# A change to a kernel

A Trainium2 kernel in Tile. Each change is traced through the code before it is run; then its result is given, and at the end why.

## The inputs

From the reference program:

~~~python
D_MODEL = 1024
BATCH = 1
SEQ = 1024
DEPTH = 2
DEC_BATCH = 8
DEC_SEQ = 1
PAST_LEN = 1024
PAGE_SIZE = 128
N_A_LAYERS = DEPTH // 2
N_B_LAYERS = DEPTH - N_A_LAYERS
MIX_WIDTH = D_MODEL
XATTN_HEADS = 4
XATTN_WIDTH = MIX_WIDTH // 4
XATTN_HEAD_DIM = XATTN_WIDTH // XATTN_HEADS
N_MEM = 256
HGRN_WIDTH = MIX_WIDTH - XATTN_WIDTH
HGRN_HEAD_DIM = 128
HGRN_HEADS = HGRN_WIDTH // HGRN_HEAD_DIM
HGRN_CHUNK = 64
SWA_HEAD_DIM = 64
SWA_WIDTH = MIX_WIDTH - XATTN_WIDTH
SWA_HEADS = SWA_WIDTH // SWA_HEAD_DIM
SWA_KV_HEADS = 4
SWA_GROUP = SWA_HEADS // SWA_KV_HEADS
SWA_KV_WIDTH = SWA_KV_HEADS * SWA_HEAD_DIM
WINDOW = 128
ROPE_THETA = 10000.0
D_FF = 4 * D_MODEL
EPS = 1e-6
kernel_name = 'yoco_hgrn2_swa_sink_memxattn_step'
_drawn_inputs = setup_inputs
def setup_inputs(seed: int = 0) -> dict:
    key = jax.random.key(seed)
    ks = iter(jax.random.split(key, 32))
    def nrm(shape, scale):
        return jax.random.normal(next(ks), shape, jnp.float32) * scale
    def gain(shape):
        return 1.0 + 0.05 * jax.random.normal(next(ks), shape, jnp.float32)
    mem_shape_c = (DEPTH, DEC_BATCH, N_MEM, XATTN_HEADS, XATTN_HEAD_DIM)
    swa_shape_c = (DEC_BATCH, WINDOW, SWA_KV_HEADS, SWA_HEAD_DIM)
    return {
        'x_prompt': nrm((BATCH, SEQ, D_MODEL), 1.0),
        'x_sample': nrm((DEC_BATCH, DEC_SEQ, D_MODEL), 1.0),
        'cache_mem_k': nrm(mem_shape_c, 1.0),
        'cache_mem_v': nrm(mem_shape_c, 1.0),
        'state_hgrn': nrm((N_A_LAYERS, DEC_BATCH, HGRN_HEADS, HGRN_HEAD_DIM, HGRN_HEAD_DIM), 0.5),
        'state_swa_k': nrm(swa_shape_c, 1.0),
        'state_swa_v': nrm(swa_shape_c, 1.0),
        'mem_prompt': nrm((BATCH, N_MEM, D_MODEL), 1.0),
        'mem_norm': gain((DEPTH, D_MODEL)),
        'w_mem_kv': nrm((DEPTH, D_MODEL, 2 * XATTN_WIDTH), D_MODEL ** -0.5),
        'w_in_a': nrm((N_A_LAYERS, D_MODEL, 4 * HGRN_WIDTH + XATTN_WIDTH), D_MODEL ** -0.5),
        'lb_logits': nrm((N_A_LAYERS, HGRN_WIDTH), 1.0),
        'hgrn_norm': gain((N_A_LAYERS, HGRN_WIDTH)),
        'w_in_b': nrm((N_B_LAYERS, D_MODEL, SWA_WIDTH + XATTN_WIDTH), D_MODEL ** -0.5),
        'sinks': nrm((N_B_LAYERS, SWA_HEADS), 0.5),
        'kv_norm': gain((D_MODEL,)),
        'w_kv': nrm((D_MODEL, 2 * SWA_KV_WIDTH), D_MODEL ** -0.5),
        'w_out': nrm((DEPTH, MIX_WIDTH, D_MODEL), MIX_WIDTH ** -0.5),
        'norm_pre_mix': gain((DEPTH, D_MODEL)),
        'norm_post_mix': gain((DEPTH, D_MODEL)),
        'norm_pre_mlp': gain((DEPTH, D_MODEL)),
        'norm_post_mlp': gain((DEPTH, D_MODEL)),
        'w_up': nrm((DEPTH, D_MODEL, D_FF), D_MODEL ** -0.5),
        'w_down': nrm((DEPTH, D_FF, D_MODEL), D_FF ** -0.5),
    }
def setup_inputs(seed=0):
    import zlib
    import numpy as np
    out = dict(_drawn_inputs(seed))
    spreads = {}
    factors = {'sinks': 8.0}
    for name, (base, spread) in spreads.items():
        noise = np.random.default_rng([zlib.crc32(name.encode()), seed]).standard_normal(out[name].shape)
        drawn = base * np.exp(spread * noise) if base else spread * noise
        out[name] = __import__('jax').numpy.asarray(drawn.astype(out[name].dtype))
    for name, factor in factors.items():
        out[name] = (out[name] * factor).astype(out[name].dtype)
    return out
~~~

## The kernel

This version passes the check below. Parts that the changes do not touch are left out, as marked.

~~~python
from contextlib import ExitStack
import numpy as np
import concourse.bass as bass
import concourse.tile as tile
from concourse import mybir
from concourse._compat import with_exitstack
F32 = mybir.dt.float32
F32R = mybir.dt.float32r
U8 = mybir.dt.uint8
AF = mybir.ActivationFunctionType
ALU = mybir.AluOpType
AX = mybir.AxisListType
P = 128
D = 1024
KT = D // P
NP_ = 1024
NS = 8
N = NP_ + NS
CH = 344
NCH = 3
# ... lines 21 to 26 left out
def trunk_kernel(ctx, tc, xT, memT, wia, wib, wkk, wkv, wmk, wo, wu, wd, cmk, cmv, sth, ssk, ssv,
                 gains, sinkb, sinkc, cosd, sind, identd, lvmd, swmd,
                 yT, mko, mvo, hpo, kpo, vpo, hso, kso, vso):
    nc = tc.nc
    V, A, T, G, S = nc.vector, nc.scalar, nc.tensor, nc.gpsimd, nc.sync
    uid = [0]
    def nm(s):
        uid[0] += 1
        return f"{s}_{uid[0]}"
    cpool = ctx.enter_context(tc.tile_pool(name="cpool", bufs=1))
    wpool = ctx.enter_context(tc.tile_pool(name="wpool", bufs=1))
# ... lines 38 to 40 left out
    BUFS = {"k": 6, "q": 4, "c": 4, "r": 3, "p": 3, "t": 2, "s": 2, "ct": 5, "sm": 12, "s8": 4,
            "mv": 1, "ph": 1, "cqs": 2, "sq8": 1, "msk": 1, "kn": 1, "kn2": 1}
    def slot(tag, shape=(P, N), dt=F32):
        return spool.tile(list(shape), dt, tag=tag, name=nm(tag), bufs=BUFS[tag])
# ... lines 45 to 57 left out
    def f32(ap):
        return ap.bitcast(F32)
    def tt(eng, out, a, b, op):
        return eng.tensor_tensor(out, a, b, op=op)
# ... lines 62 to 67 left out
    def cs(c):
        return slice(c * CH, (c + 1) * CH)
    def weave(*streams):
        todo = []
        for i, st in enumerate(streams):
            fs, a, b = st if isinstance(st, tuple) else (st, 0.0, 1.0)
            todo += [(a + (b - a) * (j + 0.5) / len(fs), i, j, f) for j, f in enumerate(fs)]
        for *_, f in sorted(todo, key=lambda t: t[:3]):
# ... lines 76 to 79 left out
    G.memset(ones, 1.0)
    eps = const([P, 1], "eps")
    G.memset(eps, EPS)
# ... lines 83 to 95 left out
    vsd = dram([NH, NS, P], "vsd")
    vnd = dram([NS, 256], "vnd")
# ... lines 98 to 109 left out
    def rstd_tok(*accs, square=None):
        st = slot("sm", (P, 4))[:RB]
        ps = psum("ax")
        for i in range(4):
            for n, acc in enumerate(accs):
# ... lines 115 to 120 left out
        A.activation(st, src, AF.Sqrt, bias=eps[:RB], scale=1.0 / D)
# ... lines 122 to 133 left out
    def rstd_cols(R, c, eighth, whole=None):
# ... lines 135 to 138 left out
        sl = slice(bl[0], bl[-1] + 1)
        if whole is not None:
            if c == NCH - 1:
# ... lines 142 to 152 left out
    def split(src, hi, lo, lo_eng):
        A.copy(hi, src)
        tt(lo_eng, lo, src, f32(hi), ALU.subtract)
    def split_gain(src, g, hi, lo):
        A.activation(hi, src, AF.Copy, scale=g)
        V.scalar_tensor_tensor(lo, src, g, f32(hi), op0=ALU.mult, op1=ALU.subtract)
    last_load = [None]
    def load_w(src, tags=None, n=None):
        raw = wpool.tile([P, D], F32, tag="wr", name=nm("wr"), bufs=2)
        if n is None:
            last_load[0] = S.dma_start(raw, src)
        else:
            raw = raw[:, :n * 256]
            S.dma_start(raw.rearrange("p (m f) -> p m f", m=n), src)
        if tags is None:
            w = wpool.tile([P, 2, D], F32R, tag="ws", name=nm("ws"), bufs=3)
# ... lines 169 to 173 left out
        split(raw, hi, lo, G)
# ... lines 175 to 179 left out
    def fold_w(i):
        src, base, nk = FOLDED[i]
        raw, hi, lo = slot("t", (P, D)), slot("s", (P, D), F32R), slot("s", (P, D), F32R)
        S.dma_start(raw, src)
        r = raw.rearrange("p (k f) -> p k f", k=nk)
        tt(G, r, r, gn[:, base:base + nk].unsqueeze(2).to_broadcast([P, nk, D // nk]), ALU.mult)
        split(raw, hi, lo, G)
        for j, t in enumerate((hi, lo)):
            S.dma_start(wfd[i, j], f32(t))
    def load_folded(i, tags=None):
        if tags is None:
            w = wpool.tile([P, 2, D], F32R, tag="ws", name=nm("ws"), bufs=3)
            hi, lo = w[:, 0], w[:, 1]
        else:
            hi, lo = (slot(t, (P, D), F32R) for t in tags)
        for j, t in enumerate((hi, lo)):
            S.dma_start(f32(t), wfd[i, j])
        return hi, lo
# ... lines 198 to 201 left out
    def dense_chunk(w, c, evac, ks=range(KT)):
        ps = psum("dn")[:, :CH]
        ks = list(ks)
        for i, k in enumerate(ks):
            mm3(ps, w[0][:, k * P:(k + 1) * P], w[1][:, k * P:(k + 1) * P], X[:, k, 0, cs(c)], X[:, k, 1, cs(c)],
                i == 0, i == len(ks) - 1)
        evac(c, ps)
    def dense(w, evac, **kw):
        for c in range(NCH):
            dense_chunk(w, c, evac, **kw)
    def mem_load():
        mt = [slot("s", (P, 4, 256)) for _ in range(2)]
# ... lines 214 to 216 left out
    def mem_norm(mt):
        sq = [slot("t", (P, 4, 256)) for _ in range(2)]
# ... lines 219 to 227 left out
    def mem_kv(l, mt, r, out):
        box = {"ps": [psum("ac") for _ in range(2)]}
        def part(kk):
            if kk % 2 == 0:
                box["x"] = xm = [slot("p", (P, 4, 256), F32R) for _ in range(2)]
                for k in range(4):
# ... lines 234 to 236 left out
                    split(t, xm[0][:, k], xm[1][:, k], G)
# ... lines 238 to 243 left out
        def last():
            kvt = slot("s" if l else "k", (P, 2, 512))
            for t in range(2):
                A.copy(kvt[:, t], box["ps"][t])
            S.dma_start(mko[l].rearrange("t p f -> p t f"), kvt[:, :, :256])
            S.dma_start(mvo[l].rearrange("t p f -> p t f"), kvt[:, :, 256:])
            k2 = [slot("k", (P, 4, 256), F32R) for _ in range(2)]
            for p in range(2):
# ... lines 252 to 254 left out
                for e in range(2):
                    src = ps[e * 64:e * 64 + 64, :256]
                    for d in range(2):
                        A.copy(k2[0][d * 64:d * 64 + 64, 2 * p + e], src)
                    for d in range(2):
                        tt(V, k2[1][d * 64:d * 64 + 64, 2 * p + e], src,
                           f32(k2[0][e * 64:e * 64 + 64, 2 * p + e]), ALU.subtract)
            if l == 0:
                mv = slot("mv", (P, 2, 256))
                V.tensor_copy(mv, kvt[:, :, 256:])
                out.extend([k2, mv])
# ... lines 266 to 270 left out
    def cq_pair(w, p, cqs, R):
        qs = [slot("q", (P, NP_), F32R) for _ in range(2)]
        def evac(c, ps):
            lim = CH if c < 2 else NP_ - 2 * CH
            dst = slice(c * CH, c * CH + lim)
            for e in range(2):
                q = qs[e]
                hi, lo = slice(e * 64, e * 64 + 64), slice(64 - e * 64, 128 - e * 64)
                A.copy(q[hi, dst], ps[hi, :lim])
                tt(V, q[lo, dst], ps[hi, :lim], f32(q[hi, dst]), ALU.subtract)
            if c == 2:
                tt(V, cqs[:, p], ps[:, lim:], R[:, -NS:], ALU.mult)
        return qs, w, evac
    class Group:
        def __init__(self, e, box, s1, vsrc, dst, first=False):
# ... lines 286 to 291 left out
        def s2(self):
            self.PT = slot("t", (P, 2, 512))
            for kb in range(2):
# ... lines 295 to 298 left out
                (A.copy if kb else V.tensor_copy)(self.PT[:, kb, js[0] * P:], ps[:, js[0] * P:])
# ... lines 300 to 313 left out
        def s4(self):
# ... lines 315 to 320 left out
            A.copy(o[:, 1], ps)
            S.dma_start(self.dst, o[:, 1])
    def group_steps(gs):
        n = len(gs)
        def step(i):
# ... lines 326 to 329 left out
            yield
# ... lines 331 to 335 left out
        for i in range(-1, n + 2):
            g = step(i)
            out += [lambda g=g: next(g, None)] * 2
        return out
    def run_groups(gs, fill):
        for i, f in enumerate(group_steps(gs)):
            f()
            if i % 2 == 0:
                for f in fill.get(i // 2 - 1, ()):
                    f()
    def mem_groups(p, qs, k2, mv, r8):
        gs = []
        for hf in range(2):
            box = {}
            for e in range(2):
                h = 2 * p + e
                def s1(Pm, den, hf=hf, e=e, h=h):
                    mx = slot("sm", (P, 4))
                    for qq in range(2):
                        ps = psum("ax")
                        for u in range(2):
                            i = hf * 4 + qq * 2 + u
                            o = ps[:, u * 256:(u + 1) * 256]
                            ql = qs[e][:, i * P:(i + 1) * P]
# ... lines 360 to 369 left out
                gs.append(Group(e, box, s1, lambda j, kb, h=h: mv[:, kb, h * 64:h * 64 + 64],
                                mixs[6 + p][:, hf * 512:(hf + 1) * 512]))
        return gs
    def mem_sample(l, cqs, qtag, ktag):
        box = {}
# ... lines 375 to 377 left out
        def start():
            qz = box["q"] = slot(qtag, (P, 576))
            G.memset(qz, 0.0)
            qv = qz[:, :544].rearrange("p (b r) -> p b r", r=68)
            for p in range(2):
                for e in range(2):
                    ro = slice(e * 64, e * 64 + 64)
                    V.tensor_copy(qv[ro, :, p * 34 + e], cqs[ro, p])
# ... lines 386 to 394 left out
        def softmax():
# ... lines 396 to 403 left out
            pz = [chunk_tile(288) for _ in range(2)]
            ps = psum("ax")
            for kb in range(2):
                G.memset(pz[kb], 0.0)
# ... lines 408 to 421 left out
        def out():
# ... lines 423 to 425 left out
            for p in range(2):
                T.transpose(ps[:, p * 32:(p + 1) * 32], avs[:, p * P:(p + 1) * P], ident[:32, :32])
                so = slot("s8", (P, NS))
                for e in range(2):
                    ro = slice(e * 64, e * 64 + 64)
                    V.tensor_copy(so[ro], ps[ro, p * 32:(p + 1) * 32].rearrange("p (b h) -> p h b", h=4)[:, 2 * p + e])
                S.dma_start(mixs[6 + p][:, NP_:], so)
# ... lines 433 to 436 left out
    def lower_bound():
        z = gn[:, G_LB:G_LB + NH]
        e, t = slot("sm", (P, NH)), slot("sm", (P, NH))
        tt(V, e, z, z, ALU.subtract)
# ... lines 441 to 443 left out
        tt(V, lb, e, e, ALU.subtract)
# ... lines 445 to 458 left out
    def proj_f(h, box, R):
        def step(c):
# ... lines 461 to 463 left out
            dense_chunk(w, c, ev)
        return [lambda c=c: step(c) for c in range(NCH)]
# ... lines 466 to 471 left out
    def proj_v(h, box, R):
        def step(c):
# ... lines 474 to 476 left out
            dense_chunk(w, c, ev)
        return [lambda c=c: step(c) for c in range(NCH)]
    def proj_vt(h, box):
        def step(b):
# ... lines 481 to 484 left out
            if b == 2:
                vs = chunk_tile(P)[:NS]
                T.transpose(ps[:NS, :P], vT[:, NP_:], ident)
                V.tensor_copy(vs, ps[:NS, :P])
# ... lines 489 to 493 left out
            A.copy(box["vt"][:, 4 * b:4 * b + 4].rearrange("p c v -> p (c v)"), ps)
        return [lambda b=b: step(b) for b in range(3)]
    def proj_silu(i, box, name, R):
        def step(c):
# ... lines 498 to 504 left out
            dense_chunk(box[name + "w"], c, ev)
        return [lambda c=c: step(c) for c in range(NCH)]
    def proj_smp(h, box, smp):
        def step():
            for i, n in enumerate("fkqg"):
                V.tensor_copy(smp[:, h, i], box[n][:, NP_:])
        return [step]
    def hgrn_head(h, lvm, box, put):
        st = {}
        def tree():
            Tw = st["Tw"] = slot("r")
            Tm = st["T"] = [box["f"][:, :NP_]]
            off = 0
            for lv in range(7):
                n = NP_ >> (lv + 1)
# ... lines 520 to 522 left out
                Tm.append(d)
# ... lines 524 to 531 left out
        def gather(lv):
            m = 1 << lv
            e = early_keys(lv).rearrange("p (a b s t) -> p a b s t", a=4, s=2, t=m)
            for d in range(2):
                A.copy(e[:, :, :, d], blocks(box["k"][:, :NP_], m, 64 // m)[:, :, d, :, d])
        def diag(hf):
# ... lines 538 to 545 left out
            sl = slice(hf * 512, hf * 512 + 512)
            tt(V, q[:, sl], q[:, sl], f[:, sl], ALU.mult)
        def level(lv):
# ... lines 549 to 555 left out
            qv, kv, tv = blocks(q[:, :NP_], m, nb), blocks(k[:, :NP_], m, nb), blocks(st["T"][lv], 1, nb)
            for d in range(2):
# ... lines 558 to 561 left out
                tt(G, o, o, tv[:, :, d, :, late].to_broadcast([P, 4, nb, m]), ALU.mult)
# ... lines 563 to 569 left out
        def keys():
            k = box["k"]
            kt = st["kt"]
            for hf in range(2):
# ... lines 574 to 577 left out
                A.copy(kt[:, 4 * hf:4 * hf + 4].rearrange("p c v -> p (c v)"), ps)
# ... lines 579 to 614 left out
        def gated(hf):
# ... lines 616 to 619 left out
            sl = slice(hf * 512, hf * 512 + 512)
            V.scalar_tensor_tensor(g[:, sl], pt, gain(G_HG, h), g[:, sl], op0=ALU.mult, op1=ALU.mult)
            put(h, sl, g[:, sl])
        return ([tree, lambda: diag(0), lambda: diag(1)] + [lambda lv=lv: level(lv) for lv in range(7)]
                + [keys, lambda: state(0), lambda: state(1), lambda: values(0), lambda: values(1),
                   lambda: gated(0), lambda: gated(1)])
    def hgrn_sample(h, smp, osb):
        box = {}
        def load():
            box["s"], box["v"] = slot("s", (P, NS, P)), slot("s", (P, NS, P))
            load_late(box["s"], sth[:, h].rearrange("b k v -> k b v"))
            S.dma_start(box["v"].rearrange("p b v -> p (b v)"),
                        vsd[h:h + 1].rearrange("o b v -> o (b v)").to_broadcast([P, NS * P]))
        def state():
            ss, vb = box["s"], box["v"]
            tt(V, ss, ss, smp[:, h, 0].unsqueeze(2).to_broadcast([P, NS, P]), ALU.mult)
            tt(G, vb, vb, smp[:, h, 1].unsqueeze(2).to_broadcast([P, NS, P]), ALU.mult)
            tt(V, ss, ss, vb, ALU.add)
            S.dma_start(hso[:, h].rearrange("b k v -> k b v"), ss)
        def out():
            ps = psum("ax")
            for b in range(NS):
                T.matmul(ps[:, b:b + 1], box["s"][:, b], smp[:, h, 2, b:b + 1], start=True, stop=True)
            V.tensor_copy(osb[:, h], ps[:, :NS])
        return [load, state, out]
    def hgrn_sample_out(h0, h1, smp, osb):
        n = (h1 - h0) * NS
# ... lines 647 to 649 left out
        for h in range(h0, h1):
            V.scalar_tensor_tensor(osb[:, h], osb[:, h], gain(G_HG, h), r[:, (h - h0) * NS:(h - h0 + 1) * NS],
# ... lines 652 to 663 left out
    u2 = const([RB, NCH, 4], "u2")
    u4 = const([RB, NCH, 4], "u4")
    def post_norm(Y, c, acc, gpost, hsrc, hdst, nxt, scaled):
        hts, box = [], {}
        def stat():
            for i, n in enumerate((3, 3, 2)):
                ht = slot("s" if i < 2 else "t", (P, 3, CH))
                S.dma_start(ht[:, :n], hsrc[3 * i:3 * i + n, :, cs(c)].rearrange("k p t -> p k t"))
                hts.append(ht)
# ... lines 673 to 678 left out
        def step(k):
            y, h = Y[k][:, cs(c)], hts[k // 3][:, k % 3]
            V.scalar_tensor_tensor(y, y, gain(gpost, k), box["r"], op0=ALU.mult, op1=ALU.mult)
            tt(V if k % 4 == 3 else G, y, y, h, ALU.add)
# ... lines 683 to 686 left out
            if k % 4:
                a = hts[0][:, 0] if k < 4 else hts[1][:, 1]
                tt(V if k < 4 else G, a, a, h, ALU.add)
            hi, lo = X[:, k, 0, cs(c)], X[:, k, 1, cs(c)]
            if scaled:
                split(y, hi, lo, G if k % 4 == 1 else V)
# ... lines 693 to 703 left out
        def next_b():
            if nxt is not None and scaled:
                A.copy(nxt[:, cs(c)], bcast(box["n"]))
        bg.extend([stat, stat_b] + [lambda k=k: step(k) for k in range(KT)] + [stat_next, next_b])
# ... lines 708 to 712 left out
    def out_early(l, box):
        box["Y"] = Y = []
        def load(c):
            ts = []
            for g in (EARLY[:3], EARLY[3:]):
                t = slot("k", (P, 3, CH))
                for i, k in enumerate(g):
                    S.dma_start(t[:, i], mixs[k][:, cs(c)])
                ts.append((g, t))
            for g, t in ts:
                for i, k in enumerate(g):
                    split(t[:, i], X[:, k, 0, cs(c)], X[:, k, 1, cs(c)], G if i == 2 else V)
        def tile(m, c):
            if c == 0:
                Y.append(slot("k"))
                box["w"] = load_w(wo[l, m])
            dense_chunk(box["w"], c, lambda c, ps: A.copy(Y[m][:, cs(c)], ps), ks=EARLY)
        return [lambda c=c: load(c) for c in range(NCH)], [lambda m=m, c=c: tile(m, c) for m in range(ME) for c in range(NCH)]
# ... lines 731 to 733 left out
    def out_late(l, box, ws, hsrc, hdst):
        Y = box["Y"]
        accs = slot("t", (P, NCH, CH))
        Y += [slot(t) for t in ("q", "q", "k", "k")]
        def full(m, c):
            def ev(c, ps):
                A.copy(Y[m][:, cs(c)], ps)
                sumsq(accs[:, c], Y[m][:, cs(c)], m == ME, G if m % 2 else V)
            dense_chunk(ws[1 + m - ME], c, ev, ks=EARLY + LATE)
        def rest(m, c):
            ps = psum("dn")[:, :CH]
            w = ws[0]
            for i, k in enumerate(LATE):
# ... lines 747 to 750 left out
            sumsq(accs[:, c], y, False, V if m % 2 else G)
        for c in range(NCH):
# ... lines 753 to 756 left out
    def out_proj(l, hsrc, hdst, gate):
        ws = [load_w(wo[l, m], tags=None if m < 3 else U_TAGS[m - 3]) for m in range(KT)]
        groups = ((6, 7, 0), (1, 2, 3), (4, 5))
        order = (6, 7, 0, 1, 2, 3, 4, 5)
        for c in range(NCH):
            for g in groups:
                t = slot("k", (P, 3, CH))
                for i, k in enumerate(g):
# ... lines 765 to 767 left out
        accs = slot("t", (P, NCH, CH))
        def ev(m):
            def f(c, ps):
                A.copy(Y[m][:, cs(c)], ps)
                sumsq(accs[:, c], Y[m][:, cs(c)], m == 0, V if m % 2 else G)
            return f
        for c in range(NCH):
            for m in range(KT):
                dense_chunk(ws[m], c, ev(m), ks=order)
                tick()
            post_norm(Y, c, accs[:, c], G_POSTMIX + 8 * l, hsrc, hdst, G_PREMLP + 8 * l, False)
    def mlp(l, hsrc, hdst, nxt, side=()):
# ... lines 780 to 782 left out
        def up_ev(g, j):
            tags = U_TAGS[(4 * g + j) % 5]
            hi, lo = slot(tags[0], (P, N), F32R), slot(tags[1], (P, N), F32R)
            u[g, j] = (hi, lo)
            def ev(c, ps):
                r = chunk_tile()
                A.activation(r, ps, AF.Relu)
                A.activation(hi[:, cs(c)], r, AF.Square)
                tt(G, r, r, r, ALU.mult)
                tt(V, lo[:, cs(c)], r, f32(hi[:, cs(c)]), ALU.subtract)
            return ev
        def up(g, j):
            w = load_w(wu[l, 4 * g + j])
            dense(w, up_ev(g, j))
        def dn_ev(g, m, acc=None):
            def ev(c, ps):
                y = Y[m][:, cs(c)]
                if g == 0:
                    A.copy(y, ps)
                else:
                    tt(V, y, y, ps, ALU.add)
                if acc is not None:
                    sumsq(acc[:, c], y, m == 0, V if m % 2 else G)
            return ev
        def dn_chunk(w, g, m, c, ev):
            ps = psum("dn")[:, :CH]
            for j in range(4):
                o = (m % 2) * 512 + j * P
                hi, lo = u[g, j]
                mm3(ps, w[0][:, o:o + P], w[1][:, o:o + P], hi[:, cs(c)], lo[:, cs(c)], j == 0, j == 3)
            ev(c, ps)
        def dn_pair(g, m2, accs=None):
            w = load_w(wd[l, g, m2])
            for m in (2 * m2, 2 * m2 + 1):
                for c in range(NCH):
                    dn_chunk(w, g, m, c, dn_ev(g, m, accs))
        ws = [load_w(wu[l, j]) for j in range(3)]
        evs = [up_ev(0, j) for j in range(3)]
        for c in range(NCH):
            for j in range(3):
                dense_chunk(ws[j], c, evs[j])
                tick(2)
        up(0, 3)
        side = list(side)
        for g in range(NG - 1):
            up(g + 1, 0)
            for m2 in range(4):
                dn_pair(g, m2)
                if side and m2 % 2:
                    side.pop(0)()
            for j in range(1, 4):
                up(g + 1, j)
        g = NG - 1
        accs = slot("t", (P, NCH, CH))
        ws = [load_w(wd[l, g, m2], tags=None if m2 < 3 else U_TAGS[(4 * NG) % 5]) for m2 in range(4)]
        for c in range(NCH):
            for m in range(KT):
                dn_chunk(ws[m // 2], g, m, c, dn_ev(g, m, accs))
                tick()
            post_norm(Y, c, accs[:, c], G_POSTMLP + 8 * l, hsrc, hdst, nxt, True)
    def swa_values(wv, vt, kvn, c, r1):
        for i in ((0, 1), (2, 3, 4), (5, 6, 7, 8))[c]:
            t0, rows = (i * P, P) if i < 8 else (960, 72)
            ps = psum("dn")
            for k in range(KT):
                w = wv[k // 4]
                o = (k % 4) * 256
                mm3(ps[:rows, :256], X[:, k, 0, t0:t0 + rows], X[:, k, 1, t0:t0 + rows],
                    w[0][:, o:o + 256], w[1][:, o:o + 256], k == 0, k == KT - 1)
            if i < 8:
                A.activation(vt[i // 4][:, i % 4], ps[:, :256], AF.Copy, scale=r1[:, i:i + 1])
            else:
                A.activation(kvn[64:72], ps[64:72, :256], AF.Copy, scale=r1[64:72, 8:9])
            tick()
        if c == NCH - 1:
            S.dma_start(vpo, vt[1][:, 3])
            S.dma_start(vso[:, 127, :], kvn[64:72])
            S.dma_start(vnd, kvn[64:72])
    def raw_tile(w):
        raw = slot("r")
        return raw, w, lambda c, ps: A.copy(raw[:, cs(c)], ps)
    def rope(raw, cosb, sinb):
        rot = slot("r")
# ... lines 866 to 888 stand in the diff
            if c == 0:
# ... lines 890 to 898 stand in the diff
            for hf in range(2):
                sl = slice(hf * 512, hf * 512 + 512)
                for e in range(2):
                    q = qs[e]
# ... lines 903 to 909 stand in the diff
        for hf in range(2):
            box = {}
            for e in range(2):
                hh = 2 * p + e
                kvh = 2 * j + e
                def s1(Pm, den, hf=hf, e=e, hh=hh):
                    kh, kl = ks[e]
                    mx, es = slot("sm", (P, 4)), slot("sm", (P, 4))
                    for qq in range(2):
                        bank = psum("ax")
                        todo = []
                        for jj in (2 * qq, 2 * qq + 1):
                            i = 4 * hf + jj
                            k0, off = (i - 1, 0) if i else (0, P)
                            n = 256 - off
                            ps = bank[:, (jj % 2) * 256:(jj % 2) * 256 + n]
                            ql = qs[e][:, i * P:(i + 1) * P]
                            T.matmul(ps, ql, kh[:, k0 * P:k0 * P + n], start=True, stop=False)
                            T.matmul(ps, ql, kl[:, k0 * P:k0 * P + n], start=False, stop=True)
                            todo.append((jj, off, ps))
                        for jj, off, ps in todo:
                            V.tensor_tensor_reduce(
                                out=Pm[:, jj, off:], in0=ps, in1=swm[:, jj % 2, off:], scale=0.125,
                                scalar=snkb[:, hh:hh + 1], op0=ALU.add, op1=ALU.max, accum_out=mx[:, jj:jj + 1])
                    V.tensor_scalar(mx, mx, -1.0, None, op0=ALU.mult)
                    A.activation(es, mx, AF.Exp, bias=snkb[:, hh:hh + 1])
                    for jj in range(4):
                        off = P if 4 * hf + jj == 0 else 0
                        A.activation(Pm[:, jj, off:], Pm[:, jj, off:], AF.Exp, bias=mx[:, jj:jj + 1],
                                     accum_out=den[:, jj:jj + 1])
                    tt(V, den, den, es, ALU.add)
                def vsrc(jj, kb, hf=hf, kvh=kvh):
                    blk = 4 * hf + jj - 1 + kb
                    return vt[blk // 4][:, blk % 4, kvh * 64:kvh * 64 + 64]
                gs.append(Group(e, box, s1, vsrc, mixs[p][:, hf * 512:(hf + 1) * 512], first=hf == 0))
        return gs
    def swa_sample(qss, knew):
        box = {}
        def load_k(j):
            kc = box["k", j] = slot("k", (P, NS, P))
            load_late(kc[:, :, 0:127], ssk[j, :, :, 1:])
            V.tensor_copy(kc[:, :, 127], knew[:, j])
            S.dma_start(kso[j], kc)
        def load_v(bg):
            vc = box["v", bg] = slot("s", (P, 4, 256))
            load_late(vc[:127], ssv[4 * bg:4 * bg + 4, 1:, :].rearrange("b t f -> t b f"))
            S.dma_start(vc[127:128], vnd[4 * bg:4 * bg + 4].rearrange("(o b) f -> o b f", o=1))
        def start(j):
            qz = box["q", j] = slot("r", (P, 864))
            G.memset(qz, 0.0)
            qv = qz.rearrange("p (b r) -> p b r", r=108)
            for g in range(3):
                for e in range(2):
                    ro = slice(e * 64, e * 64 + 64)
                    V.tensor_copy(qv[ro, :, j * 6 + 2 * g + e], qss[ro, 3 * j + g])
        def score(j):
            if j == 0:
                box["sc"] = psum("ac")
            sc = box["sc"]
            for b in range(NS):
                T.matmul(sc[:96, :P], box["q", j][:, b * 96:(b + 1) * 96], box["k", j][:, b],
                         start=j == 0 and b == 0, stop=j == 1 and b == 7)
        def softmax():
            sc = box["sc"]
            pm = chunk_tile(P)[:96]
            sm = slot("sm", (P, 6))[:96]
            V.reduce_max(sm[:, 0:1], sc[:96, :P], axis=AX.X)
            V.tensor_scalar(sm[:, 1:2], sm[:, 0:1], 0.125, snkc, op0=ALU.mult, op1=ALU.max)
            V.tensor_scalar(sm[:, 2:3], sm[:, 1:2], -1.0, None, op0=ALU.mult)
            A.activation(sm[:, 3:4], snkc, AF.Exp, bias=sm[:, 2:3])
            A.activation(pm, sc[:96, :P], AF.Exp, bias=sm[:, 2:3], scale=0.125, accum_out=sm[:, 4:5])
            tt(V, sm[:, 4:5], sm[:, 4:5], sm[:, 3:4], ALU.add)
            V.reciprocal(sm[:, 5:6], sm[:, 4:5])
            V.tensor_scalar(pm, pm, sm[:, 5:6], None, op0=ALU.mult)
            pz = box["pz"] = slot("r", (P, 864))
            G.memset(pz, 0.0)
            ps = psum("ax")
            T.transpose(ps[:, :96], pm, ident[:96, :96])
            V.tensor_copy(pz.rearrange("p (b r) -> p b r", r=108)[:, :, 0:12],
                          ps[:, :96].rearrange("p (b h) -> p b h", h=12))
# ... lines 990 to 996 left out
        def out():
            avs = chunk_tile(256)[:96]
            V.tensor_copy(avs, box["av"][:96, :256])
            so = slot("sq8", (P, 6, NS))
            ps = psum("ax")
            for j in range(2):
                T.transpose(ps[:, j * 96:(j + 1) * 96], avs[:, j * P:(j + 1) * P], ident[:96, :96])
                for e in range(2):
                    ro = slice(e * 64, e * 64 + 64)
                    V.tensor_copy(so[ro, 3 * j:3 * j + 3],
                                  ps[ro, j * 96:(j + 1) * 96].rearrange("p (b q g e) -> p q e g b", q=2, g=3, e=2)[:, j, e])
            S.dma_start(mixs[0:6, :, NP_:].rearrange("t p b -> p t b"), so)
# ... lines 1009 to 1012 left out
    accs = slot("k", (P, NCH, CH))
    r8, r1 = const([P, 8], "r8"), const([P, 9], "r1")
    H = []
    def x_load(c):
        h = [slot(t, (P, 3, CH)) for t in (("c", "r", "p"), ("c", "r", "p"), ("c", "c", "r"))[c]]
        for i, n in enumerate((3, 3, 2)):
            S.dma_start(h[i][:, :n], xT[3 * i:3 * i + n, :, cs(c)].rearrange("k p t -> p k t"))
        H.append(lambda k, h=h: h[k // 3][:, k % 3])
    def x_split(c):
        for k in range(KT):
            split_gain(H[c](k), gain(G_PREMIX, k), X[:, k, 0, cs(c)], X[:, k, 1, cs(c)])
        for k in range(KT):
            sumsq(accs[:, c], H[c](k), k == 0, G if k % 2 else V)
        A.copy(R[:, cs(c)], bcast(spread(rstd_tok(accs[:, c]))))
        rstd_cols(R, c, r8)
    R = slot("c")
    cqs = slot("cqs", (P, 2, NS))
    x_load(0)
    f0, k0, w0, ev0 = f_tile(0, R)
    x_load(1)
    qsA, w1, ev1 = cq_pair(load_w(wia[24]), 0, cqs, R)
    v0, w2, ev2 = v_tile(0, R)
    x_load(2)
    x_split(0)
    mt = mem_load()
    lvm = load_consts()
    for c in range(NCH):
        if c:
            x_split(c)
        dense_chunk(w0, c, ev0)
        dense_chunk(w1, c, ev1)
        dense_chunk(w2, c, ev2)
    S.dma_start(vso[:, 0:127, :], ssv[:, 1:, :])
    lower_bound()
    mr = mem_norm(mt)
    kv0, box1 = [], {}
    weave(mem_kv(0, mt, mr, kv0))
    cq1 = []
    def cq1_step(c):
        if c == 0:
            cq1.extend(cq_pair(load_w(wia[25]), 1, cqs, R))
        dense_chunk(cq1[1], c, cq1[2])
    boxes = [{} for _ in range(NH)]
    boxes[0].update(f=f0, k=k0, vT=v0)
    weave(mem_kv(1, mt, mr, None), [lambda c=c: cq1_step(c) for c in range(NCH)])
    smp = slot("ph", (P, NH, 4, NS))
    osb = slot("sq8", (P, NH, NS))
    def put_dram(h, sl, src):
        S.dma_start(mixs[h][:, sl], src)
    k2, mv = kv0
    weave(group_steps(mem_groups(0, qsA, k2, mv, r8) + mem_groups(1, cq1[0], k2, mv, r8)),
          proj_vt(0, boxes[0]) + proj_v(1, boxes[1], R))
    weave(proj_gate(0, boxes[0]) + proj_silu(0, boxes[0], "q", R) + proj_silu(3 * NH, boxes[0], "g", R)
          + proj_smp(0, boxes[0], smp), proj_vt(1, boxes[1]))
    ms = mem_sample(0, cqs, "p", "k")
    for h in range(NH - 1):
        b, n = boxes[h], boxes[h + 1]
        dense_steps = proj_f(h + 1, n, R) + proj_gate(h + 1, n)
        if h:
            dense_steps += proj_v(h + 1, n, R)
        q = proj_silu(h + 1, n, "q", R)
        dense_steps += q[:1] + (proj_vt(h + 1, n) if h else []) + q[1:]
        dense_steps += proj_silu(3 * NH + h + 1, n, "g", R) + proj_smp(h + 1, n, smp)
        weave(hgrn_head(h, lvm, b, put_x if h + 1 == NH - 1 else put_dram), dense_steps,
              (hgrn_sample(h, smp, osb), 0.0, 0.8), ms[4 * h - 4:4 * h] if h else [])
    osm = hgrn_sample_out(0, NH - 2, smp, osb)
    S.dma_start(mixs[0:NH - 2, :, NP_:].rearrange("t p b -> p t b"), osm)
    R2 = slot("q")
    h = NH - 1
    obox = {}
    loads, tiles = out_early(0, obox)
    wl = []
    for f in loads[:1]:
        f()
    weave(hgrn_head(h, lvm, boxes[h], put_x), (loads[1:], 0.0, 0.1), tiles,
          (hgrn_sample(h, smp, osb), 0.0, 0.6), ([lambda: wl.extend(out_late_w(0))], 0.85, 1.0))
    osm = hgrn_sample_out(NH - 2, NH, smp, osb)
    for i, k in enumerate(LATE):
        put_x(k, slice(NP_, N), osm[:, i])
    out_late(0, obox, wl, xT, hs[0])
    mlp(0, hs[0], hs[1], R2, [lambda i=i: fold_w(i) for i in range(len(FOLDED))])
    kvn = slot("ph", (72, 256))
    cqs = slot("cqs", (P, 2, NS))
    qss = slot("sq8", (P, 6, NS))
    swm = slot("msk", (P, 2, 256))
    load_late(swm, swmd)
    kr, w0, ev0 = raw_tile(load_folded(0))
    wv = [load_folded(2 + i) for i in range(2)]
    vt = [slot("c", (P, 4, 256)) for _ in range(2)]
    knew = slot("kn", (P, 2, NS))
# ... lines 1103 to 1108 stand in the diff
    k2 = [slot("k", (P, 4, 256), F32R) for _ in range(2)]
    for c in range(NCH):
# ... lines 1111 to 1117 stand in the diff
        tick()
        if c == 1:
            tick(len(bg))
            load_late(mv, mvd)
            for i in range(2):
# ... lines 1123 to 1131 stand in the diff
            cq1.extend(cq_pair(load_folded(5), 1, cqs, rn))
        dense_chunk(cq1[1], c, cq1[2])
    K1 = []
    def k1_step(c):
        if c == 0:
# ... lines 1137 to 1147 stand in the diff
    for p in range(3):
        groups += gsw[p]
    groups += mem_groups(1, cq1q, k2, mv, r8)
# ... lines 1151 to 1158 stand in the diff
    for i, fs in enumerate(swa_sample(qss, knew)):
        fill.setdefault(26 + i, []).extend(fs)
    run_groups(groups, fill)
    gate = last_load[0]
    out_proj(1, hs[1], hs[2], gate)
    mlp(1, hs[2], yT, None)
    tick(len(bg))
_SINK_ORDER = [3 * (2 * j + e) + g for j in range(2) for g in range(3) for e in range(2)]
def _alternate(t):
    t = t.reshape(NP_ // P, P, *t.shape[1:]).copy()
    t[1::2] = t[1::2, ::-1]
    return t.reshape(NP_, *t.shape[2:])
def _layout(i):
    def tiles(w):
        k, m = w.shape
        return np.ascontiguousarray(w.reshape(k // P, P, m // P, P).transpose(2, 1, 0, 3)).reshape(m // P, P, k)
    def feat(g):
        return np.ascontiguousarray(g.reshape(-1, P).T)
    d = {}
    x = np.concatenate([_alternate(i["x_prompt"][0]), i["x_sample"][:, 0]], 0)
    d["xT"] = np.ascontiguousarray(x.T).reshape(KT, P, N)
    d["memT"] = np.ascontiguousarray(i["mem_prompt"][0].T).reshape(KT, P, 256)
    d["wia"] = tiles(i["w_in_a"][0])
    perm = np.concatenate([np.arange(64) + 64 * h for h in _SINK_ORDER])
    wb = i["w_in_b"][0]
    d["wib"] = tiles(np.concatenate([wb[:, :768][:, perm], wb[:, 768:]], 1))
    d["wkk"] = tiles(i["w_kv"][:, :256])
    d["wkv"] = np.ascontiguousarray(i["w_kv"][:, 256:].reshape(2, 4, P, 256).transpose(0, 2, 1, 3)).reshape(2, P, D)
    d["wmk"] = np.ascontiguousarray(i["w_mem_kv"].reshape(2, KT, P, 512).transpose(0, 2, 1, 3)).reshape(2, P, 4, D)
    wout = i["w_out"]
    d["wo"] = np.stack([tiles(wout[0]), tiles(np.concatenate([wout[1][:768][perm], wout[1][768:]], 0))])
    d["wu"] = np.stack([tiles(i["w_up"][l]) for l in range(2)])
    wdn = i["w_down"].reshape(2, 8, 4, P, 4, 2, P)
    d["wd"] = np.ascontiguousarray(wdn.transpose(0, 1, 4, 3, 5, 2, 6)).reshape(2, 8, 4, P, D)
    d["cmk"] = np.ascontiguousarray(i["cache_mem_k"].reshape(2, 4, 2, 256, 2, P).transpose(0, 1, 5, 2, 4, 3)).reshape(2, 4, P, D)
    d["cmv"] = np.ascontiguousarray(i["cache_mem_v"].reshape(2, 4, 2, 2, P, 256).transpose(0, 1, 4, 2, 3, 5)).reshape(2, 4, P, D)
    d["sth"] = i["state_hgrn"][0]
    d["ssk"] = np.ascontiguousarray(i["state_swa_k"].reshape(NS, P, 2, P).transpose(2, 3, 0, 1))
    d["ssv"] = i["state_swa_v"].reshape(NS, P, 256)
    d["gains"] = np.ascontiguousarray(np.concatenate(
        [feat(i[k]) for k in ("mem_norm", "lb_logits", "hgrn_norm", "kv_norm", "norm_pre_mix", "norm_post_mix",
                              "norm_pre_mlp", "norm_post_mlp")], 1))
    sk = i["sinks"][0][_SINK_ORDER]
    d["sinkb"] = np.ascontiguousarray(sk)
    d["sinkc"] = np.tile(sk, NS).reshape(96, 1)
    f = np.float32
    inv = f(10000.0) ** (-np.arange(32, dtype=f) / f(32))
    pos = np.concatenate([_alternate(np.arange(NP_)), np.full(NS, 1024)]).astype(f)
    ang = pos[None, :] * inv[:, None]
    c, s = np.cos(ang).astype(f), np.sin(ang).astype(f)
    d["cosd"] = np.ascontiguousarray(np.concatenate([c, c, c, c], 0))
    d["sind"] = np.ascontiguousarray(np.concatenate([-s, s, -s, s], 0))
    d["identd"] = np.eye(P, dtype=f)
    r = np.arange(P)
    lv = []
    for l in range(7):
        m = 1 << l
        bit = (r // m) % 2
        for early in range(2):
            t = r[bit != early]
            lv.append(((r[:, None] // (2 * m)) == (t[None, :] // (2 * m))) & (bit[:, None] == early))
    d["lvmd"] = np.ascontiguousarray(np.concatenate(lv, 1).astype(f))
    a, b = r[:, None], r[None, :]
    seen = [np.concatenate(m, 1) for m in ((a + b < P - 1, b <= a), (a + b > P - 1, b >= a))]
    d["swmd"] = np.where(np.stack(seen, 1), f(0), f(-1e37)).astype(f)
    return d
_OUTS = [("yT", (KT, P, N)), ("mko", (2, 2, P, 256)), ("mvo", (2, 2, P, 256)), ("hpo", (NH, P, P)),
         ("kpo", (2, P, P)), ("vpo", (P, 256)), ("hso", (NS, NH, P, P)), ("kso", (2, P, NS, P)), ("vso", (NS, P, 256))]
def _build(arrays):
    import concourse.bacc as bacc
    nc = bacc.Bacc("TRN2", target_bir_lowering=False, num_devices=1)
    args = [nc.dram_tensor(n, a.shape, mybir.dt.from_np(a.dtype), kind="ExternalInput").ap() for n, a in arrays.items()]
    args += [nc.dram_tensor(n, s, F32, kind="ExternalOutput").ap() for n, s in _OUTS]
    with tile.TileContext(nc, schedule_with_timeline_sim=True) as tc:
        trunk_kernel(tc, *args)
    return nc
def _results(r):
    y = r["yT"].reshape(D, N).T
    return (_alternate(y[:NP_]).reshape(1, NP_, D), np.ascontiguousarray(y[NP_:]).reshape(NS, 1, D),
            r["mko"].reshape(2, 1, 256, 4, 64), r["mvo"].reshape(2, 1, 256, 4, 64),
            r["hpo"].reshape(1, 1, NH, P, P),
            np.ascontiguousarray(r["kpo"].reshape(256, P).T[::-1]).reshape(1, P, 4, 64), np.ascontiguousarray(r["vpo"][::-1]).reshape(1, P, 4, 64),
            r["hso"].reshape(1, NS, NH, P, P), np.ascontiguousarray(r["kso"].transpose(2, 3, 0, 1)).reshape(NS, P, 4, 64), r["vso"].reshape(NS, P, 4, 64))
# ... lines 1242 to 1247 left out
~~~

## The check

Each version is built for the chip and then run in the instruction-level simulator with its race detector on. The run must end, and the outputs must be finite and agree with the reference within bounds. A version can fail by a data race, a semaphore race, a deadlock, NaN or inf, wrong values, a read of memory that it has not written, or a refusal by the build. The simulator fills memory that was never written with NaN and refuses most reads of bytes that still belong to an earlier tile. Tile gives a tile its slot at its first write; tiles of one tag take their slots in the order in which the code first writes them, while other ready work may be reordered; a deadlock over slots is found when the kernel is built.

## Change 1, to the kernel above

~~~diff
--- before.py
+++ after.py
@@ -866,23 +866,26 @@
         for b in range(4):
             o = (b ^ 1) * 32
             S.dma_start(rot[b * 32:b * 32 + 32], raw[o:o + 32])
+        tt(V, raw, raw, cosb, ALU.mult)
+        yield
         tt(G, rot, rot, sinb, ALU.mult)
-        tt(V, raw, raw, cosb, ALU.mult)
         tt(V, raw, raw, rot, ALU.add)
-    def swa_keys(j, kr, cosb, sinb, knew):
-        rope(kr, cosb, sinb)
-        S.dma_start(kpo[j], kr[:, NP_ - P:NP_])
-        V.tensor_copy(knew[:, j], kr[:, NP_:])
-        ks = []
-        for e in range(2):
-            kh, kl = slot("k", (P, NP_), F32R), slot("k", (P, NP_), F32R)
-            ro = slice(e * 64, e * 64 + 64)
-            for d in range(2):
-                A.copy(kh[d * 64:d * 64 + 64], kr[ro, :NP_])
-            for d in range(2):
-                tt(G if d else V, kl[d * 64:d * 64 + 64], kr[ro, :NP_], f32(kh[ro]), ALU.subtract)
-            ks.append((kh, kl))
-        return ks
+        yield
+    def swa_keys(j, kr, cosb, sinb, knew, ks):
+        turn = rope(kr, cosb, sinb)
+        def split_keys():
+            next(turn)
+            S.dma_start(kpo[j], kr[:, NP_ - P:NP_])
+            V.tensor_copy(knew[:, j], kr[:, NP_:])
+            for e in range(2):
+                kh, kl = slot("k", (P, NP_), F32R), slot("k", (P, NP_), F32R)
+                ro = slice(e * 64, e * 64 + 64)
+                for d in range(2):
+                    A.copy(kh[d * 64:d * 64 + 64], kr[ro, :NP_])
+                for d in range(2):
+                    tt(G if d else V, kl[d * 64:d * 64 + 64], kr[ro, :NP_], f32(kh[ro]), ALU.subtract)
+                ks.append((kh, kl))
+        return [lambda: next(turn), split_keys]
     def swa_query(p, cosb, sinb, qss, qs):
         box = {}
         def chunk(c):
@@ -890,9 +893,12 @@
                 box["t"] = raw_tile(load_folded(6 + p, None if p else ("p", "p")))
             qr, w, ev = box["t"]
             dense_chunk(w, c, ev)
-            if c < NCH - 1:
-                return
-            rope(qr, cosb, sinb)
+            if c == NCH - 1:
+                box["turn"] = rope(qr, cosb, sinb)
+                next(box["turn"])
+        def split_q():
+            qr = box["t"][0]
+            next(box["turn"])
             V.tensor_copy(qss[:, p], qr[:, NP_:])
             for e in range(2):
                 qs.append(slot("q", (P, NP_), F32R))
@@ -903,7 +909,7 @@
                     hi, lo = slice(e * 64, e * 64 + 64), slice(64 - e * 64, 128 - e * 64)
                     A.copy(q[hi, sl], qr[hi, sl])
                     tt(V if e else G, q[lo, sl], qr[hi, sl], f32(q[hi, sl]), ALU.subtract)
-        return [lambda c=c: chunk(c) for c in range(NCH)]
+        return [lambda c=c: chunk(c) for c in range(NCH)] + [split_q]
     def swa_groups(p, qs, ks, vt, swm):
         j = p // 3
         gs = []
@@ -1103,6 +1109,8 @@
     cosb, sinb = slot("c"), slot("c")
     load_late(cosb, cosd)
     load_late(sinb, sind)
+    ks = [[], []]
+    keys = swa_keys(0, kr, cosb, sinb, knew, ks[0])
     Q = [[] for _ in range(6)]
     q = [swa_query(p, cosb, sinb, qss, Q[p]) for p in range(6)]
     mv = slot("mv", (P, 2, 256))
@@ -1111,7 +1119,8 @@
         dense_chunk(w0, c, ev0)
         tick()
         if c == 2:
-            ks = [swa_keys(0, kr, cosb, sinb, knew), []]
+            keys[0]()
+            dense_chunk(w1, c, ev1)
         rstd_cols(R2, c, r8, r1)
         swa_values(wv, vt, kvn, c, r1)
         q[0][c]()
@@ -1123,9 +1132,12 @@
                 load_late(f32(k2[i]), k2d[i])
             tt(V, cosb, cosb, R2, ALU.mult)
             tt(G, sinb, sinb, R2, ALU.mult)
-    rn = slot("kn2", (P, NS))
-    V.tensor_copy(rn, R2[:, NP_:])
-    qs, w1, ev1 = cq_pair(load_folded(1), 0, cqs, rn)
+            rn = slot("kn2", (P, NS))
+            V.tensor_copy(rn, R2[:, NP_:])
+            qs, w1, ev1 = cq_pair(load_folded(1, ("s", "s")), 0, cqs, rn)
+            for i in range(2):
+                dense_chunk(w1, i, ev1)
+    keys[1]()
     cq1 = []
     def cq1_step(c):
         if c == 0:
@@ -1137,11 +1149,16 @@
             K1.extend(raw_tile(load_folded(4)))
         dense_chunk(K1[1], c, K1[2])
         if c == NCH - 1:
-            ks[1].extend(swa_keys(1, K1[0], cosb, sinb, knew))
+            K1.extend(swa_keys(1, K1[0], cosb, sinb, knew, ks[1]))
+            K1[3]()
     for c in range(NCH):
         dense_chunk(w1, c, ev1)
-    steps = (q[1] + q[2] + [lambda c=c: cq1_step(c) for c in range(NCH)] + [lambda c=c: k1_step(c) for c in range(NCH)]
-             + q[3] + q[4] + q[5])
+    steps = [[] for _ in range(22)]
+    for i, fs in enumerate((q[1], q[2], [lambda c=c: cq1_step(c) for c in range(NCH)],
+                            [lambda c=c: k1_step(c) for c in range(NCH)] + [lambda: K1[4]()], q[3], q[4], q[5])):
+        for j, f in enumerate(fs):
+            steps[3 * i + j].append(f)
+    steps[0].append(q[0][3])
     groups = mem_groups(0, qs, k2, mv, r8)
     cq1q = []
     gsw = [swa_groups(p, Q[p], ks[p // 3], vt, swm) for p in range(6)]
@@ -1151,8 +1168,8 @@
     for p in range(3, 6):
         groups += gsw[p]
     fill = {}
-    for i, f in enumerate(steps):
-        fill.setdefault(int(i * 1.25), []).append(f)
+    for i, fs in enumerate(steps):
+        fill.setdefault(int(i * 1.25), []).extend(reversed(fs))
     fill.setdefault(int(8 * 1.25), []).append(lambda: cq1q.extend(cq1[0]))
     for i, f in enumerate(mem_sample(1, cqs, "r", "k")):
         fill.setdefault(20 + i // 2, []).append(f)
~~~

### Trace

1. The hunks in order.
 - `rope` becomes a generator. The `cosb` product moves ahead of the `sinb` product, with a yield after it and one at the end. Tag "r".
 - `swa_keys` returns `[lambda: next(turn), split_keys]` and fills the passed list `ks`. Tag "k".
 - `swa_query` returns three chunks plus `split_q`. Tags "r" and "q", and `qss`.
 - `ks = [[], []]` and `keys` are made before the chunk loop.
 - At c == 2, `keys[0]()` and `dense_chunk(w1, c, ev1)` run.
 - At c == 1, `rn`, `cq_pair(load_folded(1, ("s", "s")), ...)` and chunks 0 and 1 of w1 run. `keys[1]()` follows the loop.
 - K1 gains two entries. `steps` becomes 22 lists, and `fill` takes each list reversed.

2. Generator arithmetic. `turn = rope(...)` runs nothing. The first `next` allocates `rot`, issues four DMAs and `tt(V, raw, raw, cosb)`, then stops. The second runs `rot*sinb` and the add, and stops at the final yield. Each generator gets exactly two nexts: `keys[0]` and `split_keys`; chunk 2 and `split_q`; `K1[3]` and `K1[4]`. No StopIteration arises. `raw_tile` yields three items, so K1[3] and K1[4] are the new pair.

3. Does `raw *= cosb` overtake the DMAs that read the unscaled `raw` into `rot`? The DMAs are traced first and the V write second, on one tile, so Tile orders the write after them. `rot` gets unscaled values and then `sinb`, as before. The sum is the same.

4. Are R2, X and cosb complete at c == 1? `tick(len(bg))` opens that block, and by then the last post_norm is drained, including `next_b`, which writes `nxt[:, cs(2)]`. `rn` copies `R2[:, NP_:]`, columns 1024 to 1031, inside chunk 2 (688 to 1031). It is written. X for chunks 0 and 1 is also final, and cosb is scaled by R2 before the first rope at c == 2. Closed by the drain.

5. w1 slots. `("s", "s")` fills both slots of "s" (bufs 2). The last users were `hts` of post_norm, whose readers were traced in the drain. The next visible "s" user is `load_v` in the sample work, after w1's last read. ws keeps w0 and the two wv, its three slots. A (P, D) F32R tile fits a tag that also carries (P, 3, 344).

6. The context loop `for c in range(NCH): dense_chunk(w1, c, ev1)` remains after `keys[1]()`, so w1 runs twice. Does the second pass spoil anything? The evac starts with `A.copy(q[hi, dst], ps[hi, :lim])`, then writes the residue, and `cqs[:, p]` is an overwrite. Nothing accumulates outside PSUM, X is unchanged, and each `mm3` chain starts afresh with its `i == 0` flag. The second pass writes the same numbers; it only costs time.

7. "r" has three slots. First writes run: kr, q0 raw, rot of kr (c == 2, `keys[0]`), rot of q0 (c == 2, `q[0][2]`). The fourth needs a release, and the readers that release rot-k are in `keys[1]`, later in the code. Is this a cycle? `keys[1]` first does `tt(G, rot, rot, sinb)` and the add, on kr and rot-k only; neither depends on rot-q0. They first write no "r" tile, so the tag's order does not hold them behind rot-q0. They run, rot-k is released, and rot-q0 starts. No cycle.

8. "k" for `split_keys`: k2 takes two and kh/kl four, six in all, equal to bufs. Earlier "k" tiles (Y) were read in the drained work. For K1's four keys at fill 15, the old four are last read by groups 4 to 15, which need nothing from K1.

9. Step placement. Lists start at 0, 3, 6, 9, 12, 15, 18; the longest ends at 21, so 22 lists suffice. steps[0] is [q1 chunk 0, split0]; reversed, split0 runs first. steps[3] is [split1, q2 chunk 0]; reversed, the chunk runs first, taking the third "r" slot beside q1 raw and its rot. steps[12] is likewise K1 raw, rot and q3 raw: three.

10. Is every Q list filled when its group reads it? Groups: memory 0-3, p0 4-7, p1 8-11, p2 12-15, memory 16-19, then p3, p4, p5 from 20, 24, 28. `fill` k runs after the first half of step k. Splits fall at fills 0, 3, 7, 18, 22, 26, each before its first group; K1[4] at 15 precedes group 20. `cq1q` is extended at fill 10, after cq1 starts at fill 7.

11. "q" (four): memory pair, q0, q1, then at fill 7 cq1 chunk 0 before split2, a new order. cq1 takes a pair freed by the memory or q0 groups; split2 may wait for the next pair, at worst q1's, released by groups 8-11. Those groups need q1, ks and vt, not q2. Before blocking on "q", split2 has released rot-q2, so K1's rot still finds an "r" slot. R2 also held a "q" slot, but its last read is `rstd_cols` at c == 2. q3, q4, q5 follow groups 12-15, 16-19, 20-23. No cycle.

12. Fill 20-22 with `qz` on "r": q4 raw, qz, rot-q4, then q5 raw as a fourth, written before split4 in code. split4's operations need rot-q4, q4 raw and a "q" pair freed by groups 16-19, none of them q5. It can go ahead, so the slot comes free. The printed lines do not show how long qz lives, and the argument does not need it.

13. Sample readers: `qss` for p = 5 is written by split5 at fill 26, placed before `swa_sample` lists at 26 and up. `knew` row 1 is written at fill 15, and both rows of `cqs` by fill 10, before `mem_sample` starts at 20. No column is read unwritten.

14. Operand legality: the G operations take SBUF `rot`, `sinb` and `qr` only, never PSUM, in line with the Trainium skill's PSUM page, which bars GpSimd from it. The evacuations from PSUM remain on A and V.

15. Weighing: the riskiest new access is the first write of rot-q0 at c == 2, with all three "r" slots held by tiles whose last readers come later in the code. It closes because `next(turn)` in `split_keys` depends on none of it. The doubled w1 pass is idempotent. The forecast is a pass, with a slot deadlock the residual risk.

Verdict before the run: it passes the check (chance of passing: 77 in 100).

### Result

The version passed the check.

## Why change 1 passed

A near version deadlocked:

~~~text
DeadlockException: Deadlock detected!
Tile wr_1879_15541 (needed by I-15542, InstDMACopy from kernel.py::163) is waiting for a slot of tag 'wr' of pool 'wpool' (bufs=2); all of that tag's slots are held by wr_1875_15531, wr_1877_15536.
Tile ws_1432_12649 (needed by I-12650, InstDMACopy from kernel.py::196) is waiting for a slot of tag 'ws' of pool 'wpool' (bufs=3); all of that tag's slots are held by ws_1394_12281, ws_1396_12285, ws_1397_12288.
If the tiles on a line above must be live at the same time, raise bufs= for their tag or give some of them another tag.
  line 1262, in kernel: nc = _build(arrays)
[cut]
~~~

From that version to this one:

~~~diff
--- before.py
+++ after.py
@@ -1135,5 +1135,5 @@
             rn = slot("kn2", (P, NS))
             V.tensor_copy(rn, R2[:, NP_:])
-            qs, w1, ev1 = cq_pair(load_folded(1), 0, cqs, rn)
+            qs, w1, ev1 = cq_pair(load_folded(1, ("s", "s")), 0, cqs, rn)
             for i in range(2):
                 dense_chunk(w1, i, ev1)
~~~

The place closest to breaking is the load of w1 at c == 1. Tag "ws" has bufs=3, and `load_folded(0)` plus the two `load_folded(2 + i)` already fill it. All three tiles are read again at c == 2, by `dense_chunk(w0, c, ev0)` and `swa_values(wv, vt, kvn, c, r1)`.

The near version called `load_folded(1)`, a fourth "ws" tile. The message says ws_1432_12649 waits while ws_1394_12281, ws_1396_12285 and ws_1397_12288 hold the slots. The numbering fits w0, then the "r" tile that `raw_tile` names, then the pair in wv.

Their release needs the c == 2 matmuls. Those write `psum("dn")` tiles that come after the "dn" tiles of w1's chunks 0 and 1, and these chunks need the blocked load. Tiles of one tag are first written in code order, so the wait closes on itself. The "dn" link is likely, as the message names only the slots; the "wr" line is likely a consequence, not run separately.

`load_folded(1, ("s", "s"))` puts w1 in the two "s" slots, whose previous `hts` tiles were read in the post_norm work, drained by the time `tick(len(bg))` returns. The deciding rule, slots held until the last reader with first writes in code order, comes from the stated Tile rules and the message.

On a chip. No chip run of this version is shown, and a pass in the simulator leaves that open.

The trace in hindsight. The forecast was right. Step 5 decided it: w1 in "s", with "ws" held by w0 and both wv tiles. It did not say that those three are read again at c == 2, so it missed the cycle a fourth "ws" tile closes. Step 15 ranked rot-q0 above this place.

Step 14 is false in its word "only": in `split_keys` and `split_q` G also takes `kr`, `kh`, `kl` and `q`. These are `slot` tiles like `qr`, not PSUM, so its conclusion stands.

Step 11 rests on left-out lines for R2's last read, and step 12 leaves qz's lifetime open. The pass settles that neither "q" nor "r" deadlocks in this build, and that the repeated w1 pass leaves the checked outputs right.

To carry over. When a weight load is moved earlier into a chunk loop, count the tiles of its tag that later trips still read; if they fill bufs and the moved matmuls share an ordered PSUM tag with those trips, raise `bufs=` for the tag or give some of its tiles another tag, as here the load took slots of a tag whose readers are already done.
